# A change to a kernel

A Trainium2 kernel in raw Bass. Each change is traced through the code before it is run; then its result is given, and at the end why.

## The inputs

From the reference program:

~~~python
D_MODEL = 1024
BATCH = 1
SEQ = 256
DEPTH = 2
CHUNK = 64
N_META = 16
Q_BLOCK = 128
EPS = 1e-6
ROPE_THETA = 10000.0
RET_HEADS = 4
RET_QK_DIM = 128
RET_V_DIM = 128
RET_QK_W = RET_HEADS * RET_QK_DIM
RET_WIDTH = RET_HEADS * RET_V_DIM
MLA_HEADS = 4
MLA_NOPE = 128
MLA_ROPE = 64
MLA_V = 128
MLA_Q_RANK = 256
MLA_KV_RANK = 128
MLA_WIDTH = MLA_HEADS * MLA_V
MIX_WIDTH = RET_WIDTH + MLA_WIDTH
IN_SIZES = (RET_QK_W, RET_QK_W, RET_WIDTH, RET_WIDTH, MLA_Q_RANK, MLA_KV_RANK, MLA_ROPE)
D_IN = sum(IN_SIZES)
IN_SPLITS = tuple(int(s) for s in np.cumsum(IN_SIZES)[:-1])
D_FF = 3584
N_EXPERTS = 8
TOP_K = 2
N_DENSE = (DEPTH + 1) // 2
N_MOE = DEPTH // 2
kernel_name = "hybrid_retention_mla_moe_chunk_causal"
_drawn_inputs = setup_inputs
def setup_inputs(seed: int = 0) -> dict:
    key = jax.random.key(seed)
    ks = jax.random.split(key, 24)
    f32 = jnp.float32
    def nrm(k, shape, fan_in):
        return jax.random.normal(k, shape, f32) * (fan_in ** -0.5)
    def gain(k, shape):
        return 1.0 + 0.02 * jax.random.normal(k, shape, f32)
    return {
        "x": jax.random.normal(ks[0], (BATCH, SEQ, D_MODEL), f32),
        "meta_tokens": jax.random.normal(ks[1], (N_META, D_MODEL), f32),
        "attn_norm": gain(ks[2], (DEPTH, D_MODEL)),
        "w_in": nrm(ks[3], (DEPTH, D_MODEL, D_IN), D_MODEL),
        "q_norm": gain(ks[4], (DEPTH, MLA_Q_RANK)),
        "w_uq": nrm(ks[5], (DEPTH, MLA_Q_RANK, MLA_HEADS * (MLA_NOPE + MLA_ROPE)), MLA_Q_RANK),
        "kv_norm": gain(ks[6], (DEPTH, MLA_KV_RANK)),
        "w_ukv": nrm(ks[7], (DEPTH, MLA_KV_RANK, MLA_HEADS * (MLA_NOPE + MLA_V)), MLA_KV_RANK),
        "ret_out_gain": gain(ks[8], (DEPTH, RET_WIDTH)),
        "mla_out_gain": gain(ks[9], (DEPTH, MLA_WIDTH)),
        "w_out": nrm(ks[10], (DEPTH, MIX_WIDTH, D_MODEL), MIX_WIDTH),
        "ffn_norm": gain(ks[11], (DEPTH, D_MODEL)),
        "dense_w_gate": nrm(ks[12], (N_DENSE, D_MODEL, D_FF), D_MODEL),
        "dense_w_up": nrm(ks[13], (N_DENSE, D_MODEL, D_FF), D_MODEL),
        "dense_w_down": nrm(ks[14], (N_DENSE, D_FF, D_MODEL), D_FF),
        "router_w": nrm(ks[15], (N_MOE, D_MODEL, N_EXPERTS), D_MODEL),
        "moe_w_gate": nrm(ks[16], (N_MOE, N_EXPERTS, D_MODEL, D_FF), D_MODEL),
        "moe_w_up": nrm(ks[17], (N_MOE, N_EXPERTS, D_MODEL, D_FF), D_MODEL),
        "moe_w_down": nrm(ks[18], (N_MOE, N_EXPERTS, D_FF, D_MODEL), D_FF),
        "final_norm": gain(ks[19], (D_MODEL,)),
    }
def setup_inputs(seed=0):
    import zlib
    import numpy as np
    out = dict(_drawn_inputs(seed))
    spreads = {}
    factors = {'ret_out_gain': 4.641, 'final_norm': 8.163, 'q_norm': 3.572, 'ffn_norm': 3.396}
    for name, (base, spread) in spreads.items():
        noise = np.random.default_rng([zlib.crc32(name.encode()), seed]).standard_normal(out[name].shape)
        drawn = base * np.exp(spread * noise) if base else spread * noise
        out[name] = __import__('jax').numpy.asarray(drawn.astype(out[name].dtype))
    for name, factor in factors.items():
        out[name] = (out[name] * factor).astype(out[name].dtype)
    return out
~~~

## The kernel

This version passes the check below. Parts that the changes do not touch are left out, as marked.

~~~python
from contextlib import ExitStack
import numpy as np
import concourse.bass as bass
from concourse import mybir
F32 = mybir.dt.float32
F32R = mybir.dt.float32r
I32 = mybir.dt.int32
ALU = mybir.AluOpType
ACT = mybir.ActivationFunctionType
AX = mybir.AxisListType
P = 128
D = 1024
DK = D // P
META = 16
FRAMES = 256
# ... lines 16 to 20 left out
ROPE = 64
SCALE = (P + ROPE) ** -0.5
DFF = 3584
EXPERTS = 8
CAP = 128
# ... lines 26 to 45 left out
PASSES = ROUNDS * EXPERTS
SLOT_COLS = PASSES + 1
# ... lines 48 to 50 left out
C_ID = 4 * L
C_TRI, C_IOTA = C_ID + P, C_ID + 2 * P
# ... lines 53 to 89 left out
def build(nc, stream, h0, gains, router_w, fnorm, consts, out):
    with ExitStack() as ctx:
        def sb(name, shape, dt=F32):
            return ctx.enter_context(nc.sbuf_tensor(name, shape, dt))
        def sem(name):
            return ctx.enter_context(nc.semaphore(name))
# ... lines 96 to 99 left out
        sq = sb("sq", [P, 8 * L])
        sq3 = sq[:, :].rearrange("p (k t) -> p k t", k=8)
# ... lines 102 to 112 left out
        into_tokens = parts[:, 6 * D:6 * D + FRAMES]
        ae = parts[:, 2 * DK * CAP:4 * DK * CAP].rearrange("p (b n) -> p b n", b=4)
        ae_hi, ae_lo = [ae[:, 0, :], ae[:, 1, :]], [ae[:, 2, :], ae[:, 3, :]]
# ... lines 116 to 119 left out
        ones = sb("ones", [P, P])[:, :]
        warm = sb("warm", [P, 1])
        eps_sb = sb("eps_sb", [P, 1])
        nmx = sb("nmx", [P, HEADS, 3])
        sums = sb("sums", [P, HEADS, 3])
# ... lines 125 to 137 stand in the diff
            at[0] += n
            assert at[0] <= SCRATCH, at[0]
            return a
        def carve3(a, b):
            return carve(a * b).rearrange("p (a b) -> p a b", a=a)
# ... lines 143 to 145 left out
        qpe, kpe, ckv, cq = carve3(2, L), carve(L), carve(L), carve3(2, L)
# ... lines 147 to 149 left out
        std = carve3(HEADS, L)
        STx, STy = carve3(2, DECAY), carve3(2, L)
        at[0] = 0
# ... lines 153 to 159 stand in the diff
        graded = carve(512)
        route = carve3(EXPERTS, 2)
        nxt = carve(2)
        far = carve3(2, EXPERTS)
        logit, sel, gate = carve3(2, EXPERTS), carve3(2, EXPERTS), carve3(2, EXPERTS)
# ... lines 165 to 168 left out
        cnt = carve(4)
        fin = carve3(2, 4)
        res = carve3(2, D)
        dev_tok = carve3(2, 4)
# ... lines 173 to 180 left out
        bank = [ctx.enter_context(nc.psum_tensor(f"bank{i}", [P, 512], F32)) for i in range(8)]
        slot_in = [sem(f"slot_in{i}") for i in range(MOE_SLOTS)]
        direct_used, split_hi, split_lo, w_used = sem("direct_used"), sem("split_hi"), sem("split_lo"), sem("w_used")
        af_ready, mixf_ready, mix_hi = sem("af_ready"), sem("mixf_ready"), sem("mix_hi")
        first_in, first_hi, first_lo = [sem(f"first_in{u}") for u in range(2)], sem("first_hi"), sem("first_lo")
        half_summed = sem("half_summed")
        row_hi, row_ready, sq_summed, mla_read = sem("row_hi"), sem("row_ready"), sem("sq_summed"), sem("mla_read")
        eps_ready, mean_ready, mean_rooted = sem("eps_ready"), sem("mean_ready"), sem("mean_rooted")
        g_done, g_scaled, rg_scaled = sem("g_done"), sem("g_scaled"), sem("rg_scaled")
# ... lines 190 to 197 stand in the diff
        out_done, out_free = sem("out_done"), sem("out_free")
        rot_ready, rope_done = sem("rot_ready"), sem("rope_done")
        c_ready = sem("c_ready")
        sc_done, sc_free, p1_ready, exp_done, p2_ready = (
            sem("sc_done"), sem("sc_free"), sem("p1_ready"), sem("exp_done"), sem("p2_ready"))
        pt_done, pt_free, rs_done, decayed = sem("pt_done"), sem("pt_free"), sem("rs_done"), sem("decayed")
        silu_g, mix_ready, wo_done = sem("silu_g"), sem("mix_ready"), sem("wo_done")
        gu_done, silu_done, a_ready, d_done = sem("gu_done"), sem("silu_done"), sem("a_ready"), sem("d_done")
        link_sem = sem("vector_link")
        lg_done, sel_ready, pos_done = sem("lg_done"), sem("sel_ready"), sem("pos_done")
        gexp_in, gexp_out = sem("gexp_in"), sem("gexp_out")
# ... lines 209 to 215 stand in the diff
        table_set, table_out, slot_ready, pair_ready, slot_out, table_in = (
            sem("table_set"), sem("table_out"), sem("slot_ready"), sem("pair_ready"), sem("slot_out"), sem("table_in"))
        gates_ready, hn_out, rows_in, rows_set = sem("gates_ready"), sem("hn_out"), sem("rows_in"), sem("rows_set")
        acc_out, acc_in = sem("acc_out"), sem("acc_in")
        e_link = sem("expert_link")
        fsq, fstd, res_ready = sem("final_squares"), sem("final_std"), sem("res_ready")
        y_hi_ready, y_lo_ready, fin_eps, fin_scale = sem("y_hi_ready"), sem("y_lo_ready"), sem("fin_eps"), sem("fin_scale")
        graded_ready, last_half = sem("graded_ready"), sem("last_half")
        y_half = sem("y_half")
        def col(c, n=P):
            return c_sb[:, c:c + n]
        ident, tri = col(C_ID), col(C_TRI)
# ... lines 228 to 261 left out
        def _(sp):
            def load(n, cols=UNIT):
# ... lines 264 to 269 left out
                sp.dma_start(ring[:, n % SLOTS, 0:cols], stream[n, :, 0:cols]).then_inc(slot_in[n % SLOTS], 16)
            sp.dma_start(g_sb[:, :], gains).then_inc(gains_in, 16)
            def load_rows(q):
                sp.dma_start(hT[:, 2 * q:2 * q + 2, :], h0[:, 2 * q:2 * q + 2, :]).then_inc(x_in[q], 16)
            def load_half(u, j):
                c = slice(j * UNIT // 2, (j + 1) * UNIT // 2)
                sp.dma_start(ring[:, u, c], stream[u, :, c]).then_inc(slot_in[u] if j else first_in[u], 16)
# ... lines 277 to 285 left out
            sp.dma_start(c_sb[:, :], consts).then_inc(const_in, 16)
            sp.dma_start(rw_sb[:, :, :], router_w).then_inc(rw_in, 16)
            for n in range(3, MOE_AT):
                b = n - ATTN1_AT if n >= ATTN1_AT else n
                load(n, used_cols.get(b, UNIT) if b < ATTN_UNITS else UNIT)
                if n == ATTN1_AT + U_T2:
                    sp.wait_ge(rope_done, 2 * N_ROPES)
                    sp.dma_start(gain_row, fnorm[:, 1, :]).then_inc(gain_in, 16)
            def load_round(r):
                with sp.Fori(0, EXPERTS) as e:
                    it = r * EXPERTS + e
                    for m in range(FFN_UNITS):
                        if m == SLOTS:
                            sp.wait_ge(tok_free, 4)
                        before = SLOTS if 2 <= m < SLOTS else MOE_SLOTS
                        sp.wait_ge(split_lo, it * FFN_UNITS + (MOE_SPLIT + m - before + 1))
                        sp.dma_start(moe_slot(m), stream[e * FFN_UNITS + (MOE_AT + m), :, :]).then_inc(slot_in[m % MOE_SLOTS], 16)
            sp.wait_ge(direct_used, len(DIRECT_OF))
            load_round(0)
            sp.wait_ge(rounds_ready, 1)
            rounds = sp.value_load(rounds_sb[0:1, 0:1], min_val=1, max_val=2)
            with sp.If(rounds > 1):
                with sp.Fori(1, rounds) as r:
                    load_round(r)
            with sp.Else():
                sp.nop()
            sp.wait_ge(res_ready, 1)
# ... lines 313 to 320 stand in the diff
            nc.gpsimd.memset(ones, 1.0).then_inc(ones_set, 1)
            nc.gpsimd.memset(eps_sb[:], EPS).then_inc(ones_set, 1)
            nc.gpsimd.memset(nmx[:], 0.0).then_inc(ones_set, 1)
            nc.gpsimd.memset(sums[:], 1.0).then_inc(ones_set, 1)
            pool.wait_ge(gains_in, 16)
            pool.wait_ge(rw_in, 16)
# ... lines 327 to 352 stand in the diff
            for n in range(4):
                pool.indirect_dma_start(
                    out=slot_rows, out_offset=bass.IndirectOffsetOnAxis(ap=tok_slot[:, n:n + 1], axis=0),
                    in_=tok_pair[:, n, :], in_offset=None).then_inc(slot_out, 16)
            pool.wait_ge(slot_out, 64)
# ... lines 358 to 364 stand in the diff
            def rows_of(n):
                pool.indirect_dma_start(
                    out=x_rows, out_offset=None, in_=hn_rows,
                    in_offset=bass.IndirectOffsetOnAxis(ap=slot_sb[:, n, 0:1], axis=0),
                    bounds_check=FRAMES - 1, oob_is_err=False).then_inc(rows_in, 16)
            def add_rows(n):
                pool.indirect_dma_start(
                    out=acc_rows, out_offset=bass.IndirectOffsetOnAxis(ap=slot_sb[:, n, 0:1], axis=0),
                    in_=ye, in_offset=None, compute_op=ALU.add).then_inc(acc_out, 16)
            def passes(first):
                for n in range(first, first + EXPERTS):
# ... lines 376 to 382 stand in the diff
                pool.dma_start(acc[:, :, :], acc_rows[0:FRAMES, :].rearrange("(t p) d -> p t d", t=2)).then_inc(acc_in, 16)
            passes(0)
            pool.wait_ge(rounds_ready, 1)
# ... lines 386 to 392 left out
        def _(pe):
# ... lines 394 to 400 left out
            def mm(dst, lhsT, rhs, start, stop, inc=None):
                return release(nc.tensor.matmul(dst, lhsT, rhs, start=start, stop=stop), inc)
# ... lines 403 to 405 left out
            def mm3(dst, sta, mov, start, stop, inc=None):
                mm(dst, sta[0], mov[0], start, False)
                mm(dst, sta[1], mov[0], False, False)
                mm(dst, sta[0], mov[1], False, stop, inc)
            def keep_clock(count, b=6):
                for _ in range(count):
                    mm(bank[b][:, 0:P], ones, ones, True, True)
# ... lines 413 to 415 left out
            def attention(layer):
# ... lines 417 to 598 left out
                def wo(d, heads, last):
                    w = [x.rearrange("p (k c) -> p k c", k=DK)[:, :, (d % 2) * P:(d % 2 + 1) * P]
                         for x in split(pe, u0 + U_WO + d // 2)]
                    for k in heads:
                        if d == 0 and k < HEADS:
                            pe.wait_ge(mix_ready, 5 * layer + 2 + k)
                        m = [x[:, k % 4, p0:L] for x in (ret_parts if k < HEADS else mla_parts)[layer]]
                        inc = wo_done if last and k == 3 else mla_read if (d, k) == (DK - 1, DK - 1) else None
                        mm3(bank[(d + 4) % 8][:, p0:L], [x[:, k, :] for x in w], m, k == 4, last and k == 3, inc)
                    if last and d % 2:
                        used_up.append((w_used, 1))
                p0 = f0
                latent, retained = range(4, 8), range(4)
# ... lines 612 to 623 left out
                if layer == 0:
                    wo(6, latent, False)
                    wo(7, latent, False)
                    wo(6, retained, True)
                    wo(7, retained, True)
                else:
                    logits(0, 4)
# ... lines 631 to 638 stand in the diff
                if k0 == 0:
                    pe.wait_ge(rw_ready, 1)
                    pe.wait_ge(h_added, added + 4)
                for k in range(k0, k1):
                    pe.wait_ge(h_added, added + k + 1)
                    for t in range(2):
                        p0 = TILES[t][0]
                        mm(bank[6 + t][:, 0:EXPERTS], hT[:, k, p0:p0 + P], rw_gain[:, k, :],
                           k == 0, k == DK - 1, lg_done if t == 1 and k == DK - 1 else None)
            def turn_tokens(part):
                pe.wait_ge(h_added, added + (DK if part else 6))
# ... lines 650 to 691 left out
            def routing():
                pe.wait_ge(sel_ready, 1)
                pe.wait_ge(h_added, 16 + DK * CHUNKS)
# ... lines 695 to 703 stand in the diff
                    pe.wait_ge(gained_ready, 2 * half + 2)
                    for i in range(4):
                        d = 4 * half + i
                        for t in range(2):
                            mm(bank[7 - half][:, i * CAP:(i + 1) * CAP], res[:, t, d * P:(d + 1) * P],
# ... lines 709 to 711 left out
                pe.wait_ge(gwt_ready, 1)
                pe.wait_ge(tok_free, 4)
            def turn_rows(it):
                pe.wait_ge(rows_in, it * 16 + 16)
# ... lines 716 to 722 left out
            def scatter_last():
                for half in range(2):
                    c = slice(half * 512, (half + 1) * 512)
                    for t in range(2):
                        pe.wait_ge(y_hi_ready, half + 1)
                        mm(bank[2 * half + t][:, :], into_tokens[:, t * P:(t + 1) * P], y_hi[:, c], True, False)
                        pe.wait_ge(y_lo_ready, half + 1)
                        mm(bank[2 * half + t][:, :], into_tokens[:, t * P:(t + 1) * P], y_lo[:, c], False, True, sc_out)
            def expert(it, last=False):
                def ready(key):
                    m = MOE_SPLIT + MOE_ORDER.index(key)
                    pe.wait_ge(split_lo, it * FFN_UNITS + (m + 1))
                    return w_hi[:, m % HSLOTS, :], w_lo[:, m % HSLOTS, :]
                def into(kind, c):
                    dst = bank[(0 if kind == "g" else 2) + c % 2]
                    for i in range(2):
                        if (kind, c) == ("g", 0):
                            pe.wait_ge(xg_ready, it * 2 + i + 1)
# ... lines 741 to 747 left out
                def turn_hidden(c):
                    pe.wait_ge(e_af, it * MOE_CHUNKS + c + 1)
# ... lines 750 to 752 left out
                def down(c):
                    for i in range(2):
# ... lines 755 to 759 left out
                        if i == 0:
                            pe.wait_ge(e_a, it * MOE_CHUNKS + c + 1)
                        for ff in range(2):
                            f = 2 * i + ff
                            a = [x[c % 2][:, f * CAP:(f + 1) * CAP] for x in (ae_hi, ae_lo)]
                            for half in range(2):
                                end = c == MOE_CHUNKS - 1 and f == 3
                                mm3(bank[4 + half][:, :], a, [x[:, ff, half * 512:(half + 1) * 512] for x in w],
                                    c == 0 and f == 0, end, w_used if end and half == 1 else None)
                        if not (c == MOE_CHUNKS - 1 and i == 1):
# ... lines 770 to 785 stand in the diff
                    into("g", c)
                    turn_hidden(c - 1)
# ... lines 788 to 794 left out
            pe.wait_ge(ones_set, 4)
            keep_clock(21)
# ... lines 797 to 804 stand in the diff
            with pe.Fori(0, last) as it:
                expert(it)
# ... lines 807 to 809 left out
        def _(act):
            A = nc.scalar.activation
            def high(n):
                arrived(act, UNIT_OF[n])
                if n >= HSLOTS:
                    act.wait_ge(w_used, n - HSLOTS + 1)
                A(w_hi[:, n % HSLOTS, :], slot(UNIT_OF[n]), ACT.Copy).then_inc(split_hi, 1)
# ... lines 817 to 820 left out
            def row_high(n, k):
# ... lines 822 to 827 left out
                A(row(n, k)[0], hT[:, k, :], ACT.Copy, scale=row_gain(n, k)).then_inc(row_hi, 1)
            def row_square(k):
                A(sq3[:, k, :], hT[:, k, :], ACT.Square).then_inc(sq_ready, 1)
            def row_root(n):
                act.wait_ge(ms_done, n + 1)
                A(std[:, 3, :], norm_bank(n)[:, 0:L], ACT.Sqrt, bias=eps_sb[:, 0:1], scale=1.0 / D).then_inc(std_ready, 1)
# ... lines 834 to 848 left out
            def attention(layer):
# ... lines 850 to 857 left out
                def keep_square(name, dst, sq_dst):
                    s = src(name)
                    A(dst[:, first_of(name, layer):], s, ACT.Copy)
                    A(sq_dst[:, first_of(name, layer):], s, ACT.Square).then_inc(out_free, 1)
                def mean(name, dst, n):
                    A(dst, src(name), ACT.Copy, scale=1.0 / n).then_inc(out_free, 1)
                def root(name, dst, n):
                    A(dst[:, first_of(name, layer):], src(name), ACT.Sqrt, bias=eps_sb[:, 0:1], scale=1.0 / n).then_inc(out_free, 1)
                def keep_raw(name):
# ... lines 867 to 870 left out
                    half = ROPE // 2 if "pe" in name else P // 2
# ... lines 872 to 887 left out
                    A(STx[:, h % 2, :], x[:, 0:3 * P], ACT.Copy)
                    A(STy[0:META, h % 2, f0:L], y[0:META, f0:L], ACT.Copy).then_inc(pt_free, 1)
# ... lines 890 to 901 stand in the diff
                mean("scq", std[:, 1, :], QR)
                for name in ROPES[2:9]:
                    keep_raw(name)
# ... lines 905 to 912 stand in the diff
                    else:
                        keep_raw(name)
                for h in range(HEADS):
# ... lines 916 to 921 stand in the diff
                for h in range(HEADS):
                    keep(f"rT{h}", std[:, h, :])
# ... lines 924 to 928 left out
                for name in OUTS[OUTS.index("g0"):]:
# ... lines 930 to 952 left out
                    elif name == "sR":
                        high(b + 12)
                        act.wait_ge(rg_scaled, 2 * layer + 2)
                        A(rg[:, :, f0:L], rg[:, :, f0:L], ACT.Silu).then_inc(silu_g, 1)
# ... lines 957 to 959 left out
            def dense():
                for m, (kind, c) in enumerate(FFN_ORDER):
# ... lines 962 to 967 left out
                    if kind == "g":
                        act.wait_ge(g_scaled, c + 1)
                        A(sil_dense, sil_dense, ACT.Silu).then_inc(silu_done, 1)
            def turn_copies():
                def copy(n):
                    part, t = n // 2, n % 2
                    act.wait_ge(tok_done, n + 1)
# ... lines 975 to 999 stand in the diff
                def high_of(m):
                    n = MOE_SPLIT + m
                    act.wait_ge(slot_in[m % MOE_SLOTS], it * (16 * FFN_UNITS // MOE_SLOTS) + moe_arrivals(m))
                    act.wait_ge(w_used, it * FFN_UNITS + (n - HSLOTS + 1))
                    A(w_hi[:, n % HSLOTS, :], moe_slot(m), ACT.Copy).then_inc(split_hi, 1)
# ... lines 1005 to 1015 stand in the diff
                    if not final or m + HSLOTS < FFN_UNITS:
                        high_of(m + HSLOTS)
                    if (kind, i) == ("g", 1) and c:
# ... lines 1019 to 1024 stand in the diff
            high_half(0, 0)
            for k in range(DK):
# ... lines 1027 to 1041 left out
            high(SPLIT_OF[ATTN1_AT] + 2)
            attention(1)
            high(MOE_SPLIT - 1)
            high(MOE_SPLIT)
# ... lines 1046 to 1055 stand in the diff
            with act.Fori(0, last) as it:
                expert(it)
            expert(last, final=True)
            for half in range(2):
                act.wait_ge(y_half, half + 1)
                A(y_hi[:, half * 512:(half + 1) * 512], bank[4 + half][:, :], ACT.Copy,
                  scale=slot_gate[:, last + 1, :]).then_inc(y_hi_ready, 1)
                if half == 0:
                    A(warm[:, :], eps_sb[:, :], ACT.Sqrt)
            def square(n):
                half, t = n // 2, n % 2
                c = slice(half * 512, (half + 1) * 512)
                act.wait_ge(acc_added, n + 1)
                A(res[:, t, c], acc[:, t, c], ACT.Square, scale=D ** -0.5, accum_out=fin[:, t, half:half + 1]).then_inc(fsq, 1)
            square(0)
            square(1)
            for t in range(2):
                square(2 + t)
                act.wait_ge(fsq, 3 + t)
                act.wait_ge(fin_eps, t + 1)
                A(fin[:, t, 3:4], fin[:, t, 1:2], ACT.Sqrt, bias=fin[:, t, 2:3]).then_inc(fstd, 1)
# ... lines 1077 to 1082 stand in the diff
            chain = [0]
            def link(ins, inc=None):
                if inc is not None:
                    ins.then_inc(inc, 1)
                    dve.wait_ge(inc, 1)
                    return
                chain[0] += 1
                ins.then_inc(link_sem, 1)
                dve.wait_ge(link_sem, chain[0])
            def low(n):
                dve.wait_ge(split_hi, n + 1)
                V.tensor_tensor(w_lo[:, n % HSLOTS, :], slot(UNIT_OF[n]), w_hi[:, n % HSLOTS, :].bitcast(F32),
                                ALU.subtract).then_inc(split_lo, 1)
# ... lines 1096 to 1105 left out
            def half_squares(n):
                dve.wait_ge(sq_ready, n * DK + 4)
                V.tensor_tensor(sq3[:, 2:4, :], sq3[:, 0:2, :], sq3[:, 2:4, :], ALU.add).then_inc(half_summed, 1)
            def sum_squares(n):
# ... lines 1110 to 1113 left out
                V.tensor_tensor(sq3[:, 3, :], sq3[:, 2, :], sq3[:, 3, :], ALU.add).then_inc(sq_summed, 1)
# ... lines 1115 to 1117 left out
            def attention(layer):
# ... lines 1119 to 1195 left out
                V.tensor_tensor(std[:, 0:2, :], std[:, 0:2, :], std[:, 2:3, :].to_broadcast([P, 2, L]), ALU.add).then_inc(mean_ready, 1)
# ... lines 1197 to 1202 left out
                link(V.tensor_tensor(sin_r[:, :], sin_r[:, :], r_row[:, :], ALU.mult))
                rope(5)
                rope(6)
                rope(7)
# ... lines 1207 to 1219 stand in the diff
                    normalise(h)
                low(b + 9)
                low(b + 10)
                low(b + 11)
# ... lines 1224 to 1227 left out
                V.reciprocal(sq3[:, 0, f0:L], sq3[:, 0, f0:L]).then_inc(pack_ready, 1)
# ... lines 1229 to 1243 left out
                V.reciprocal(sq3[:, 2, f0:L], sq3[:, 2, f0:L]).then_inc(pack_ready, 1)
# ... lines 1245 to 1279 left out
            def gained(part):
                dve.wait_ge(gain_in, 16)
                s = slice(part * 512, (part + 1) * 512)
                for t in range(2):
                    dve.wait_ge(tok_free, 2 * part + t + 1)
                    V.tensor_tensor(res[:, t, s], acc[:, t, s], gain_row[:, s], ALU.mult).then_inc(gained_ready, 1)
            def dense():
                def add(c, ds):
                    for d in ds:
# ... lines 1289 to 1291 left out
                        V.tensor_tensor(hT[:, d, :], hT[:, d, :], bank[4 + d % 4][:, 0:L], ALU.add).then_inc(h_added, 1)
# ... lines 1293 to 1319 left out
            def routing():
# ... lines 1321 to 1327 left out
                earlier = col(C_LOW, E * E).rearrange("p (a b) -> p a b", a=E).unsqueeze(1).to_broadcast([P, 2, E, E])
                ca, cb = [x.rearrange("p (t a) b -> p t a b", t=2) for x in (cmp_a, cmp_b)]
                V.tensor_tensor(ca, la, lb, ALU.is_gt)
                link(V.tensor_tensor(cb, la, lb, ALU.is_equal))
                link(V.tensor_tensor(cb, cb, earlier, ALU.mult))
# ... lines 1333 to 1370 stand in the diff
                for i, oh in ((0, oh1), (1, oh2)):
                    link(V.tensor_tensor(placed, oh, place, ALU.mult))
                    link(V.tensor_reduce(slot_f[:, :, i:i + 1], placed, axis=AX.X, op=ALU.add))
                link(V.tensor_scalar(slot_up, slot_f, float(CAP * SLOT_COLS), float(EXPERTS - CAP * SLOT_COLS), ALU.is_ge, ALU.mult))
                V.tensor_tensor(tok_slot[:, :].rearrange("p (t i) -> p t i", t=2), slot_f, slot_up, ALU.add).then_inc(slot_ready, 1)
                dve.wait_ge(gexp_out, 1)
                link(V.tensor_scalar(v12[:, :, 3:4], v12[:, :, 2:3], 1.0, None, ALU.add))
# ... lines 1378 to 1383 stand in the diff
                for j in range(2):
                    dve.wait_ge(e_xhi, n * 2 + j + 1)
                    d = slice(4 * j, 4 * j + 4)
                    V.tensor_tensor(x_lo[:, d, :], bank[7 - j][:, :].rearrange("p (a b) -> p a b", a=4),
                                    x_hi[:, d, :].bitcast(F32), ALU.subtract).then_inc(xg_ready, 1)
            def add_out(j):
                dve.wait_ge(sc_out, j + 1)
                half, t = j // 2, j % 2
                a = acc[:, t, half * 512:(half + 1) * 512]
                V.tensor_tensor(a, a, bank[j][:, :], ALU.add).then_inc(acc_added, 1)
            def expert(it, final=False):
                def low_of(m):
                    n = MOE_SPLIT + m
                    dve.wait_ge(split_hi, it * FFN_UNITS + (n + 1))
                    V.tensor_tensor(w_lo[:, n % HSLOTS, :], moe_slot(m), w_hi[:, n % HSLOTS, :].bitcast(F32),
                                    ALU.subtract).then_inc(split_lo, 1)
                def hidden(c):
                    dve.wait_ge(e_ahi, it * MOE_CHUNKS + c + 1)
                    V.tensor_tensor(ae_lo[c % 2], bank[6 if c < MOE_CHUNKS - 1 else 3][:, :], ae_hi[c % 2].bitcast(F32),
                                    ALU.subtract).then_inc(e_a, 1)
# ... lines 1404 to 1410 stand in the diff
                    if not final or m + HSLOTS < FFN_UNITS:
                        low_of(m + HSLOTS)
                    if (kind, i) == ("g", 1) and c:
# ... lines 1414 to 1432 left out
            low(SPLIT_OF[ATTN1_AT] + 1)
            half_squares(2)
            sum_squares(2)
            low(SPLIT_OF[ATTN1_AT] + 2)
            attention(1)
            routing()
            dve.wait_ge(rounds_ready, 1)
            last = dve.value_load(rounds_sb[0:1, 1:2], min_val=EXPERTS - 1, max_val=PASSES - 1)
            with dve.Fori(0, last) as it:
                expert(it)
            expert(last, final=True)
            def y_low(half):
                c = slice(half * 512, (half + 1) * 512)
                dve.wait_ge(y_hi_ready, half + 1)
# ... lines 1447 to 1449 left out
            dve.wait_ge(acc_in, 16)
            dve.wait_ge(fn_in, 16)
# ... lines 1452 to 1461 stand in the diff
                dve.wait_ge(fstd, t + 1)
                V.reciprocal(fin[:, t, 3:4], fin[:, t, 3:4]).then_inc(fin_scale, 1)
                dve.wait_ge(fin_scale, t + 1)
                c = slice(0, 512 if t else D)
# ... lines 1466 to 1502 left out
def kernel(**inputs):
# ... lines 1504 to 1512 left out
    for layer in range(2):
        at = 0 if layer == 0 else ATTN1_AT
        rq, rk, rv, rg, cq, ckv, kr = _np.split(x["w_in"][layer], [512, 1024, 1536, 2048, 2304, 2432], axis=1)
# ... lines 1516 to 1560 left out
~~~

## The check

Each version is built for the chip and then run in the instruction-level simulator with its race detector on. The run must end, and the outputs must be finite and agree with the reference within bounds. A version can fail by a data race, a semaphore race, a deadlock, NaN or inf, wrong values, a read of memory that it has not written, or a refusal by the build. The simulator fills memory that was never written with NaN and refuses most reads of bytes that still belong to an earlier tile.

## Change 1, to the kernel above

~~~diff
--- before.py
+++ after.py
@@ -125,13 +125,14 @@
         rounds_sb = sb("rounds_sb", [P, 2], I32)
         r_row = sb("r_row", [P, L])
         cos_r, sin_r = sb("cos_r", [P, L]), sb("sin_r", [P, L])
-        slot_sb = sb("slot_sb", [P, SLOT_COLS, 2], I32)
+        slot_sb = sb("slot_sb", [P, SLOT_COLS, 3], I32)
         slot_gate = sb("slot_gate", [P, SLOT_COLS + 1, 1])
-        tok_pair = sb("tok_pair", [P, 4, 2], I32)
+        slot_norm = sb("slot_norm", [P, SLOT_COLS, 1])
+        tok_pair = sb("tok_pair", [P, 4, 3], I32)
         tok_slot = sb("tok_slot", [P, 4], I32)
         hn_rows = nc.dram_tensor("hn_rows", (FRAMES, D), F32).ap()
         acc_rows = nc.dram_tensor("acc_rows", (FRAMES + CAP, D), F32).ap()
-        slot_rows = nc.dram_tensor("slot_rows", (P * SLOT_COLS, 2), I32).ap()
+        slot_rows = nc.dram_tensor("slot_rows", (P * SLOT_COLS, 3), I32).ap()
         at = [0]
         def carve(n):
             a = scratch[:, at[0]:at[0] + n]
@@ -153,7 +154,6 @@
         a_dense, sil_dense = carve3(2, L), carve3(2, L)
         at[0] = 0
         acc = carve3(2, D)
-        hn_tok = carve3(2, D)
         sil_moe, a_moe = carve(512), carve(512)
         ye = carve(D)
         G, G_last = carve3(2, CAP), carve3(2, CAP)
@@ -190,8 +190,7 @@
         a_hi_ready = sem("a_hi_ready")
         const_in, fn_in, out_stored = sem("const_in"), sem("fn_in"), sem("out_stored")
         x_in, gains_in, rw_in = [sem(f"x_in{q}") for q in range(4)], sem("gains_in"), sem("rw_in")
-        gain_in, rw_ready, tok_sum, tok_std, tokhn_ready = (
-            sem("gain_in"), sem("rw_ready"), sem("tok_sum"), sem("tok_std"), sem("tokhn_ready"))
+        gain_in, rw_ready, tok_sum, tok_std = sem("gain_in"), sem("rw_ready"), sem("tok_sum"), sem("tok_std")
         pack_ready, tok_square, gained_ready = sem("pack_ready"), sem("tok_square"), sem("gained_ready")
         ones_set = sem("ones_set")
         sq_ready, ms_done, std_ready, h_added = sem("sq_ready"), sem("ms_done"), sem("std_ready"), sem("h_added")
@@ -209,7 +208,7 @@
         tok_done, tok_free = sem("tok_done"), sem("tok_free")
         rounds_ready = sem("rounds_ready")
         e_gu, e_silu, e_a = sem("e_gu"), sem("e_silu"), sem("e_a")
-        e_af, at_done, e_ahi, e_xhi, r_ready = sem("e_af"), sem("at_done"), sem("e_ahi"), sem("e_xhi"), sem("r_ready")
+        e_af, at_done, e_ahi, e_xhi, total_done = sem("e_af"), sem("at_done"), sem("e_ahi"), sem("e_xhi"), sem("total_done")
         ye_ready, sc_out, acc_added = sem("ye_ready"), sem("sc_out"), sem("acc_added")
         gwt_done, gwt_ready, g_ready, gt_done, xg_ready = (
             sem("gwt_done"), sem("gwt_ready"), sem("g_ready"), sem("gt_done"), sem("xg_ready"))
@@ -313,8 +312,6 @@
             sp.dma_start(out[0:P, :], res[:, 0, :]).then_inc(out_stored, 16)
             sp.wait_ge(res_ready, 2)
             sp.dma_start(out[P:2 * P, 0:512], res[:, 1, 0:512]).then_inc(out_stored, 16)
-            sp.wait_ge(last_half, 1)
-            sp.dma_start(out[P:2 * P, 512:D], res[:, 1, 512:D]).then_inc(out_stored, 16)
             sp.wait_ge(out_stored, 48)
         @block.gpsimd
         def _(pool):
@@ -327,26 +324,22 @@
             g = g_sb[:, G_FFN + DK:G_FFN + 2 * DK].unsqueeze(2).to_broadcast([P, DK, EXPERTS])
             nc.gpsimd.tensor_tensor(rw_gain[:, :, :], rw_sb[:, :, :], g, ALU.mult).then_inc(rw_ready, 1)
             nc.gpsimd.iota(slot_sb[:, :, 0:1], [[0, SLOT_COLS]], base=FRAMES, channel_multiplier=1).then_inc(table_set, 1)
-            nc.gpsimd.memset(slot_sb[:, :, 1:2], 0).then_inc(table_set, 1)
+            nc.gpsimd.memset(slot_sb[:, :, 1:3], 0).then_inc(table_set, 1)
             for t in range(2):
                 nc.gpsimd.iota(tok_pair[:, 2 * t:2 * t + 2, 0:1], [[0, 2]], base=t * P, channel_multiplier=1).then_inc(table_set, 1)
             nc.gpsimd.memset(slot_gate[:, 0:1, :], 0.0).then_inc(table_set, 1)
-            pool.wait_ge(table_set, 5)
-            slots = slot_rows.rearrange("(c n) two -> c n two", c=P)
+            nc.gpsimd.memset(slot_norm[:, 0:1, :], 1.0).then_inc(table_set, 1)
+            pool.wait_ge(table_set, 6)
+            slots = slot_rows.rearrange("(c n) w -> c n w", c=P)
             pool.dma_start(slots, slot_sb[:, :, :]).then_inc(table_out, 16)
             pool.wait_ge(const_in, 16)
             pool.dma_start(acc_rows[FRAMES:FRAMES + CAP, :], c_sb[:, 0:D]).then_inc(acc_out, 16)
             pool.wait_ge(gain_in, 16)
-            pool.wait_ge(tok_free, 4)
+            pool.wait_ge(tok_free, 2)
             nc.gpsimd.memset(x_rows, 0.0).then_inc(rows_set, 1)
             pool.dma_start(fn_sb, fnorm[:, 0, :]).then_inc(fn_in, 16)
             pool.wait_ge(gained_ready, 4)
-            pool.wait_ge(r_ready, 1)
-            for t in range(2):
-                nc.gpsimd.tensor_tensor(hn_tok[:, t, :], res[:, t, :], dev_tok[:, t, 3:4].to_broadcast([P, D]),
-                                        ALU.mult).then_inc(tokhn_ready, 1)
-            pool.wait_ge(tokhn_ready, 2)
-            pool.dma_start(hn_rows.rearrange("(t p) d -> p t d", t=2), hn_tok[:, :, :]).then_inc(hn_out, 16)
+            pool.dma_start(hn_rows.rearrange("(t p) d -> p t d", t=2), res[:, :, :]).then_inc(hn_out, 16)
             pool.wait_ge(table_out, 16)
             pool.wait_ge(slot_ready, 1)
             pool.wait_ge(pair_ready, 1)
@@ -358,7 +351,8 @@
             pool.dma_start(slot_sb[:, :, :], slots).then_inc(table_in, 16)
             pool.wait_ge(table_in, 16)
             nc.gpsimd.tensor_copy(slot_gate[:, 1:SLOT_COLS + 1, :], slot_sb[:, :, 1:2].bitcast(F32)).then_inc(gates_ready, 1)
-            pool.wait_ge(gates_ready, 1)
+            nc.gpsimd.tensor_copy(slot_norm[:, 1:SLOT_COLS, :], slot_sb[:, 1:SLOT_COLS, 2:3].bitcast(F32)).then_inc(gates_ready, 1)
+            pool.wait_ge(gates_ready, 2)
             pool.dma_start(acc_rows[0:FRAMES, :].rearrange("(t p) d -> p t d", t=2), acc[:, :, :]).then_inc(acc_out, 16)
             pool.wait_ge(rows_set, 1)
             pool.wait_ge(hn_out, 16)
@@ -376,7 +370,7 @@
                     pool.wait_ge(gt_done, 2 * n + 2)
                     rows_of(n + 1)
                     if n:
-                        pool.wait_ge(ye_ready, n + 1)
+                        pool.wait_ge(ye_ready, n)
                         add_rows(n - 1)
             def take_back(count):
                 pool.wait_ge(acc_out, 32 + 16 * (count - 1))
@@ -631,8 +625,10 @@
                     wo(6, [*latent, *retained], True)
                     turn_tokens(0)
                     logits(4, 6)
-                    wo(7, [*latent, *retained], True)
-                    logits(6, 8)
+                    wo(7, latent, False)
+                    logits(6, 7)
+                    wo(7, retained, True)
+                    logits(7, 8)
                     turn_tokens(1)
             added = 8 + DK * CHUNKS
             def logits(k0, k1):
@@ -695,9 +691,9 @@
                 b = bank[2]
                 mm(b[:, 0:8], tri, sel[:, 0, :], True, True)
                 mm(b[:, 8:16], ones, sel[:, 0, :], True, False)
-                mm(b[:, 8:16], tri, sel[:, 1, :], False, True)
-                mm(b[:, 16:24], ones, sel[:, 0, :], True, False)
-                mm(b[:, 16:24], ones, sel[:, 1, :], False, True, pos_done)
+                mm(b[:, 8:16], tri, sel[:, 1, :], False, True, pos_done)
+                mm(bank[3][:, 0:8], ones, sel[:, 0, :], True, False)
+                mm(bank[3][:, 0:8], ones, sel[:, 1, :], False, True, total_done)
             def gather_first():
                 pe.wait_ge(g_ready, 1)
                 for half in range(2):
@@ -770,16 +766,15 @@
                             used_up.append((w_used, 1))
                 def down_by_halves():
                     c = MOE_CHUNKS - 1
-                    w = [None, None]
                     pe.wait_ge(e_a, it * MOE_CHUNKS + c + 1)
-                    for half in range(2):
-                        for f in range(4):
-                            i = f // 2
-                            if half == 0 and f % 2 == 0:
-                                w[i] = [x.rearrange("p (f n) -> p f n", f=2) for x in ready(("d", c, i))]
-                            a = [x[c % 2][:, f * CAP:(f + 1) * CAP] for x in (ae_hi, ae_lo)]
-                            mm3(bank[4 + half][:, :], a, [x[:, f % 2, half * 512:(half + 1) * 512] for x in w[i]],
-                                False, f == 3, y_half if f == 3 else None)
+                    for i in range(2):
+                        w = [x.rearrange("p (f n) -> p f n", f=2) for x in ready(("d", c, i))]
+                        for half in range(2):
+                            for ff in range(2):
+                                f = 2 * i + ff
+                                a = [x[c % 2][:, f * CAP:(f + 1) * CAP] for x in (ae_hi, ae_lo)]
+                                mm3(bank[4 + half][:, :], a, [x[:, ff, half * 512:(half + 1) * 512] for x in w],
+                                    False, f == 3, y_half if f == 3 else None)
                 into("g", 0)
                 into("u", 0)
                 for c in range(1, MOE_CHUNKS):
@@ -797,8 +792,9 @@
             attention(0)
             dense()
             attention(1)
+            keep_clock(5, 3)
             routing()
-            keep_clock(4, 3)
+            keep_clock(2, 6)
             gather_first()
             pe.wait_ge(rounds_ready, 1)
             last = pe.value_load(rounds_sb[0:1, 1:2], min_val=EXPERTS - 1, max_val=PASSES - 1)
@@ -890,12 +886,12 @@
                 act.wait_ge(sq_summed, 2 * layer + 1)
                 keep_square("ckv", ckv, sq3[:, 0, :])
                 keep_raw("kpe")
+                keep_square("cq0", cq[:, 0, :], sq3[:, 1, :])
+                keep_square("cq1", cq[:, 1, :], sq3[:, 2, :])
                 row_root(2 * layer)
                 act.wait_ge(std_ready, 2 * layer + 1)
                 A(std[:, 2, :], std[:, 3, :], ACT.Square, scale=EPS ** 0.5).then_inc(eps_ready, 1)
                 high(b + 3)
-                keep_square("cq0", cq[:, 0, :], sq3[:, 1, :])
-                keep_square("cq1", cq[:, 1, :], sq3[:, 2, :])
                 high(b + 4)
                 keep_raw("q0")
                 mean("sckv", std[:, 0, :], KVR)
@@ -905,8 +901,8 @@
                     if name == "q1":
                         act.wait_ge(mean_ready, layer + 1)
                         A(std[:, 0:2, :], std[:, 0:2, :], ACT.Sqrt).then_inc(mean_rooted, 1)
-                    if name in ("q1", "q3", "k3"):
-                        high(b + 5 + ["q1", "q3", "k3"].index(name))
+                    if name in ("q1", "q3"):
+                        high(b + 5 + ["q1", "q3"].index(name))
                 for name in OUTS[OUTS.index("qn0"):OUTS.index("kn0")]:
                     if name[1] == "n":
                         keep(name, qn[:, int(name[-1]), :])
@@ -916,6 +912,7 @@
                     keep(f"kn{h}", kn[:, h, :])
                 for t, (_, rows) in enumerate(TILES):
                     keep(f"v{t}", vm[0:rows, t, :], rows, 512)
+                high(b + 7)
                 high(b + 8)
                 exps(0)
                 exps(1)
@@ -975,25 +972,27 @@
                     A(acc[:, t, part * 512:(part + 1) * 512], bank[4 * part + t][:, :], ACT.Copy).then_inc(tok_free, 1)
                 def square(n):
                     part, t = n // 2, n % 2
-                    act.wait_ge(tok_free, n + 1)
-                    A(sq[:, n * 512:(n + 1) * 512], acc[:, t, part * 512:(part + 1) * 512], ACT.Square,
+                    act.wait_ge(tok_done, n + 1)
+                    A(sq[:, n * 512:(n + 1) * 512], bank[4 * part + t][:, :], ACT.Square,
                       accum_out=dev_tok[:, t, part:part + 1]).then_inc(tok_square, 1)
-                for part in range(2):
-                    for n in (0, 1):
-                        copy(2 * part + n)
-                    for n in (0, 1):
-                        square(2 * part + n)
-                    if part == 0:
-                        A(warm[:, :], eps_sb[:, :], ACT.Sqrt)
+                copy(0)
+                copy(1)
+                square(0)
+                square(1)
+                A(warm[:, :], eps_sb[:, :], ACT.Sqrt)
+                square(2)
+                square(3)
+                copy(2)
                 act.wait_ge(tok_sum, 1)
                 A(dev_tok[:, :, 2:3], dev_tok[:, :, 2:3], ACT.Sqrt, bias=eps_sb[:, 0:1], scale=1.0 / D).then_inc(tok_std, 1)
+                copy(3)
             def scatter_copy(it):
                 act.wait_ge(w_used, it * FFN_UNITS + MOE_SPLIT)
                 act.wait_ge(acc_out, it * 16 + 16)
                 A(ye[:, 0:512], bank[4][:, :], ACT.Copy, scale=slot_gate[:, it, :])
                 A(ye[:, 512:1024], bank[5][:, :], ACT.Copy, scale=slot_gate[:, it, :]).then_inc(ye_ready, 1)
-            def take(n, halves=range(2)):
-                for j in halves:
+            def take(n):
+                for j in range(2):
                     act.wait_ge(gt_done, n * 2 + j + 1)
                     A(x_hi[:, 4 * j:4 * j + 4, :], bank[7 - j][:, :].rearrange("p (a b) -> p a b", a=4), ACT.Copy).then_inc(e_xhi, 1)
             def expert(it, final=False):
@@ -1005,11 +1004,10 @@
                 def hidden(c):
                     act.wait_ge(at_done, it * MOE_CHUNKS + c + 1)
                     A(ae_hi[c % 2], bank[6 if c < MOE_CHUNKS - 1 else 3][:, :], ACT.Copy).then_inc(e_ahi, 1)
-                scatter_copy(it)
                 for m, (kind, c, i) in enumerate(MOE_ORDER):
                     if (kind, i) == ("u", 1):
                         act.wait_ge(e_gu, it * MOE_CHUNKS + c + 1)
-                        A(sil_moe, bank[c % 2][:, :], ACT.Silu).then_inc(e_silu, 1)
+                        A(sil_moe, bank[c % 2][:, :], ACT.Silu, scale=slot_norm[:, it, :]).then_inc(e_silu, 1)
                     last = (kind, c, i) == ("d", MOE_CHUNKS - 2, 0)
                     if last:
                         hidden(c + 1)
@@ -1019,6 +1017,8 @@
                         hidden(c - 1)
                     if last and not final:
                         take(it + 1)
+                if not final:
+                    scatter_copy(it + 1)
             act.wait_ge(ones_set, 4)
             A(warm[:, :], eps_sb[:, :], ACT.Sqrt)
             act.wait_ge(gains_in, 16)
@@ -1046,10 +1046,9 @@
             high(MOE_SPLIT + 1)
             turn_copies()
             high(MOE_SPLIT + 2)
-            take(0, (0,))
+            take(0)
             act.wait_ge(gexp_in, 1)
             A(v12[:, :, 2:3], v12[:, :, 2:3], ACT.Exp).then_inc(gexp_out, 1)
-            take(0, (1,))
             A(warm[:, :], eps_sb[:, :], ACT.Silu)
             act.wait_ge(rounds_ready, 1)
             last = act.value_load(rounds_sb[0:1, 1:2], min_val=EXPERTS - 1, max_val=PASSES - 1)
@@ -1077,6 +1076,8 @@
             act.wait_ge(graded_ready, 1)
             act.wait_ge(fin_scale, 2)
             A(res[:, 1, 512:D], graded, ACT.Copy, scale=fin[:, 1, 3:4]).then_inc(last_half, 1)
+            act.wait_ge(last_half, 1)
+            act.dma_start(out[P:2 * P, 512:D], res[:, 1, 512:D]).then_inc(out_stored, 16)
         @block.vector
         def _(dve):
             V = nc.vector
@@ -1207,13 +1208,12 @@
                 for r in range(8, N_ROPES):
                     rope(r)
                 low(b + 6)
-                low(b + 7)
                 dve.wait_ge(ones_set, 4)
                 arrived(dve, u0 + U_T1)
                 for h in range(HEADS - 1):
                     mask_max(h)
-                    if h == 1:
-                        low(b + 8)
+                    if h < 2:
+                        low(b + 7 + h)
                 normalise(0)
                 mask_max(HEADS - 1)
                 for h in range(1, HEADS):
@@ -1333,38 +1333,39 @@
                 link(V.tensor_tensor(ca, ca, cb, ALU.add))
                 link(V.tensor_reduce(rank, ca, axis=AX.X, op=ALU.add))
                 link(V.tensor_scalar(sel, rank, 2.0, None, ALU.is_lt), sel_ready)
+                dve.wait_ge(tok_square, 4)
+                V.tensor_tensor(dev_tok[:, :, 2:3], dev_tok[:, :, 0:1], dev_tok[:, :, 1:2], ALU.add).then_inc(tok_sum, 1)
                 V.tensor_scalar(far, sel, -4096.0, 4096.0, ALU.mult, ALU.add)
                 V.tensor_scalar(oh1, rank, 0.0, None, ALU.is_equal)
                 link(V.tensor_scalar(oh2, rank, 1.0, None, ALU.is_equal))
-                dve.wait_ge(tok_square, 4)
-                V.tensor_tensor(dev_tok[:, :, 2:3], dev_tok[:, :, 0:1], dev_tok[:, :, 1:2], ALU.add).then_inc(tok_sum, 1)
-                gained(1)
                 dve.wait_ge(pos_done, 1)
                 for t in range(2):
                     x = V.tensor_tensor(route[:, 0:E, t], far[:, t, :], bank[2][:, t * E:(t + 1) * E], ALU.add)
                 link(x)
                 dve.wait_ge(tok_std, 1)
-                link(V.reciprocal(dev_tok[:, :, 3:4], dev_tok[:, :, 2:3]), r_ready)
+                link(V.reciprocal(dev_tok[:, :, 3:4], dev_tok[:, :, 2:3]))
                 for t in range(2):
                     x = V.tensor_scalar(G[:, t, :], col(C_IOTA, CAP), route[:, 0, t:t + 1], dev_tok[:, t, 3:4],
                                         ALU.is_equal, ALU.mult)
                 x.then_inc(g_ready, 1)
-                link(V.tensor_reduce(cnt[:, 0:1], bank[2][:, 16:24], axis=AX.X, op=ALU.max))
+                dve.wait_ge(total_done, 1)
+                link(V.tensor_reduce(cnt[:, 0:1], bank[3][:, 0:8], axis=AX.X, op=ALU.max))
                 link(V.tensor_scalar(cnt[:, 1:2], cnt[:, 0:1], float(CAP), -float(CAP), ALU.is_gt, ALU.mult))
                 link(V.tensor_scalar(nxt, route[:, EXPERTS - 1, :], cnt[:, 1:2], None, ALU.add))
                 for t in range(2):
                     x = V.tensor_scalar(G_last[:, t, :], col(C_IOTA, CAP), nxt[:, t:t + 1], None, ALU.is_equal)
                 x.then_inc(g_ready, 1)
+                gained(1)
                 V.tensor_scalar(rounds_sb[:, 1:2], cnt[:, 1:2], -EXPERTS / CAP, EXPERTS - 1.0, ALU.mult, ALU.add)
                 V.tensor_scalar(rounds_sb[:, 0:1], cnt[:, 0:1], float(CAP), 1.0, ALU.is_gt, ALU.add).then_inc(rounds_ready, 1)
+                dve.wait_ge(gwt_done, 1)
+                V.tensor_copy(into_tokens, bank[3][:, 0:FRAMES]).then_inc(gwt_ready, 1)
+                take(0)
                 for i, oh in ((0, oh1), (1, oh2)):
                     link(V.tensor_tensor(gate, oh, logit, ALU.mult))
                     link(V.tensor_reduce(v12[:, :, i:i + 1], gate, axis=AX.X, op=ALU.add))
                 link(V.tensor_tensor(v12[:, :, 2:3], v12[:, :, 1:2], v12[:, :, 0:1], ALU.subtract))
                 V.tensor_tensor(v12[:, :, 2:3], v12[:, :, 2:3], dev_tok[:, :, 3:4], ALU.mult).then_inc(gexp_in, 1)
-                dve.wait_ge(gwt_done, 1)
-                V.tensor_copy(into_tokens, bank[3][:, 0:FRAMES]).then_inc(gwt_ready, 1)
-                take(0)
                 low(MOE_SPLIT + 2)
                 link(V.scalar_tensor_tensor(out=place, in0=route[:, 0:E, 0:2].rearrange("p e t -> p t e"), scalar=float(SLOT_COLS),
                                        in1=col(C_IOTA, E).unsqueeze(1).to_broadcast([P, 2, E]), op0=ALU.mult, op1=ALU.add))
@@ -1378,6 +1379,9 @@
                 link(V.reciprocal(v12[:, :, 3:4], v12[:, :, 3:4]))
                 link(V.tensor_tensor(v12[:, :, 2:3], v12[:, :, 2:3], v12[:, :, 3:4], ALU.mult))
                 pair_gate = tok_pair[:, :, 1:2].bitcast(F32).rearrange("p (t i) n -> p t i n", t=2)
+                pair_norm = tok_pair[:, :, 2:3].bitcast(F32).rearrange("p (t i) n -> p t i n", t=2)
+                for i in range(2):
+                    V.tensor_copy(pair_norm[:, :, i, :], dev_tok[:, :, 3:4])
                 V.tensor_copy(pair_gate[:, :, 0, :], v12[:, :, 3:4])
                 V.tensor_copy(pair_gate[:, :, 1, :], v12[:, :, 2:3]).then_inc(pair_ready, 1)
             def take(n):
@@ -1404,7 +1408,8 @@
                 for m, (kind, c, i) in enumerate(MOE_ORDER):
                     if (kind, i) == ("u", 1):
                         dve.wait_ge(e_silu, it * MOE_CHUNKS + c + 1)
-                        V.tensor_tensor(a_moe, bank[2 + c % 2][:, :], sil_moe, ALU.mult).then_inc(e_af, 1)
+                        V.scalar_tensor_tensor(out=a_moe, in0=bank[2 + c % 2][:, :], scalar=slot_norm[:, it, :], in1=sil_moe,
+                                               op0=ALU.mult, op1=ALU.mult).then_inc(e_af, 1)
                     last = (kind, c, i) == ("d", MOE_CHUNKS - 2, 0)
                     if last:
                         hidden(c + 1)
@@ -1452,10 +1457,10 @@
             add_out(0)
             y_low(1)
             add_out(1)
+            add_out(2)
+            add_out(3)
             dve.wait_ge(fsq, 2)
             V.tensor_scalar(fin[:, :, 2:3], fin[:, :, 0:1], EPS, None, ALU.add).then_inc(fin_eps, 2)
-            add_out(2)
-            add_out(3)
             dve.wait_ge(acc_added, 4)
             V.tensor_tensor(graded, acc[:, 1, 512:D], fn_sb[:, 512:D], ALU.mult).then_inc(graded_ready, 1)
             for t in range(2):
~~~

### Trace

1. Hunks in order.
- `slot_sb`, `tok_pair`, `slot_rows` widen from 2 to 3 words; new `slot_norm` [P, 17, 1].
- `hn_tok`, `tokhn_ready` and `r_ready` go; `total_done` comes.
- SP loses the store of the last half of `res`; ACT issues it.
- Pool: one memset covers words 1:3 of `slot_sb`; a new memset of `slot_norm[:, 0:1]`; `table_set` 6; the `x_rows` memset waits `tok_free` 2 instead of 4; `hn_rows` takes `res`; second copy on `gates_ready`; `ye_ready` n+1 becomes n.
- PE: `wo(7)` is split around `logits(6, 7)`; totals move to bank 3; `down_by_halves` is reordered; `keep_clock` moves.
- ACT: cq squares come earlier; `high(b + 7)` comes later; `turn_copies` squares read PSUM; `scatter_copy` moves to the expert's end; Silu takes a scale; `take(0)` is whole.
- DVE: `low(b + 7)` comes later; routing is reordered; `pair_norm` is written; the up product takes a scalar; `add_out(2)` and `add_out(3)` come earlier.

2. Table arithmetic. `hn_rows` now holds gained rows without the norm. For expert 0, `G` multiplies by `dev_tok[:, t, 3:4]`, so its norm must be 1: `memset(slot_norm[:, 0:1, :], 1.0)`. Columns 1..16 come from word 2 of the table. A first-round slot is pos*17+e; an overflow slot adds 8-128*17, which gives column e+8. Trip 1 reads column 1, trip 8 column 8, trip 15 column 15. Both Silu(norm*g) and norm*u are right. An empty slot has norm 0 and yields 0. The values agree.

3. `scatter_copy` count. In expert(it), ACT ends with `scatter_copy(it + 1)`, so `ye_ready` is 1 after expert 0. Pool at n=1 waits 1, at n=7 waits 7, at n=15 waits 15. Its wait `acc_out` 16n+16 at n=1 is 32 (the rows from `c_sb` and initial rows); at n=2 it is 48, after `add_rows(0)`. `w_used` names the end of the previous expert, which PE reaches because the splits and `hidden` were issued before. Does PE overwrite bank 4 early? `down(0)` waits `e_a`, which follows ACT's later Silu and `hidden`, behind the scatter on its FIFO. The lines at 755-759 are left out; the printed waits suffice.

4. `slot_norm[:, 0]`: who orders the memset before the first reads? The readers in trip 0 are ACT's `scale=slot_norm[:, it, :]` and DVE's `scalar=slot_norm[:, it, :]`, for chunk 0. The writer is Pool. The memset increments `table_set`, whose only printed wait is Pool's `pool.wait_ge(table_set, 6)`. Later Pool signals could carry the order: `table_out`, `acc_out`, `rows_set`, `fn_in`, `hn_out`, `slot_out`, `table_in`, `gates_ready`, `rows_in`, `acc_in`.

5. Each one in turn. ACT waits `acc_out` only in `scatter_copy`. Before the change `scatter_copy(it)` opened expert 0 with `acc_out` 16, which also covered `slot_gate[:, 0]`; now the first such wait stands after all of expert 0's Silus. DVE waits `fn_in` and `acc_in` only after the experts. PE waits `rows_in` in `turn_rows`; row set 1 is taken by ACT at `("d", MOE_CHUNKS - 2, 0)`, long after chunk 0's Silu. ACT's `e_gu` chain goes back to `xg_ready`, `e_xhi`, `gt_done`, `g_ready`, all PE, ACT and DVE.

6. Do Pool's earlier signals help? `ones_set` and `rw_ready` are incremented by instructions before the new memset, so a wait on them proves nothing about a later one. `rounds_ready` is DVE's. No printed path leads from the memset to the two reads. The Trainium skill's overview states that engines run in parallel and synchronise only through semaphores. In time the memset is early, so the value would be 1.0, but nothing orders it. Columns 1 and up are covered: `gates_ready` 2, then the gather, `rows_in`, PE.

7. `x_rows` memset at `tok_free` 2. PE can then still run `wo(7, retained)`, which reads `ret_parts`. Does `x_rows` share those bytes? Its definition is left out; this stays open. It is not in `sq[:, 0:2048]` by the older order either, since `square(2)` and `square(3)` formerly ran after `tok_free` 4 as well.

8. Bank 3. `keep_clock(5, 3)` and the totals write it after `attention(1)`, where `wo(7)` used bank (7+4)%8 = 3. `turn_tokens(1)` waits `h_added, added + DK`, so DVE has read it. DVE reads the totals after `total_done`, before the second `g_ready`; the transposed `G_last` for `into_tokens` can only follow that. `keep_clock(2, 6)` comes after `sel_ready`, so the logits are read. Closed.

9. Routing cycles. `copy(3)` waits `tok_sum`; DVE gives it after `tok_square` 4 and before `gained(1)`, which waits `tok_free` 4. ACT's `take(0)` comes wholly before `gexp_in`, and DVE's `take(0)` comes before giving it. PE's half 1 needs `gained_ready` 4, given before DVE waits `gwt_done`. No cycle.

10. `high(b + 7)` after the v copies. Would kn or v need that split? DVE's `low(b + 6)` comes after every rope, the query rope of `w_uq` included, so `w_uq` is not split b+6. After `high(b + 12)` the next printed one for layer 1 is `MOE_SPLIT - 1`, which matches 14 split units with both up-projections used directly. The map itself is left out; nothing printed shows a cycle.

11. Tail. `down_by_halves` still gives `y_half` at f=3 for half 0, then half 1. `add_out(2)` needs `y_hi_ready` 2, which ACT gives before any square; `fsq` 2 needs `acc_added` 1 and 2. No cycle. `out_stored` 48 is the total of three stores; ACT waits `last_half` before its own.

12. Operands. The up product has one PSUM tensor, one SBUF tensor and an SBUF pointer scalar, all from partition 0. That keeps to one PSUM tensor input. `pair_norm` copies precede the `pair_ready` increment on DVE's queue.

13. Ranking. The certain finding is step 6: the `slot_norm` column 0 memset on Pool against ACT's first Silu, then DVE's first scaled product, with the `acc_out` wait that stood there moved away. It holds on every schedule where the detector judges by semaphores. Step 7 is only possible. The forecast is a data race in SBUF.

Verdict before the run: it fails with a data race (chance of passing: 30 in 100).

### Result

The version failed with a data race.

~~~text
RaceCondition: Single-core race (core 0)
READ(slot_norm) without proper synchronization with prior op WRITE(slot_norm) which is Pool instruction #16, but this READ is only synchronized with Pool instructions through #10.
Prior Instruction I-1059 :  PL Memset out=[dt.float32@slot_norm_set:[[17, 128], [1, 1]]] mode=Const constant=1065353216  update:S[table_set]++1
Current Instruction I-7727 : ACT Activation out=[dt.float32@scratch_set+2048:[[13632, 128], [1, 512]]] in=[dt.float32@bank0_set:[[512, 128], [1, 512]], 0, dt.float32@slot_norm_set:R[Activation_tmp_7725][[17, 128], [1, 1]], 0] func=ActivationFunctionType.Silu  update:S[e_silu]++1
~~~

## Trying a fix

Steps 4 to 6 found this. Pool instruction #16 is the memset of `slot_norm[:, 0:1, :]`; I-7727 is ACT's Silu with that scale, ordered only through Pool #10. ACT needs a `table_set` 6 wait before its loop; `e_silu` then carries the order to DVE.

~~~diff
--- before.py
+++ after.py
@@ -1051,4 +1051,5 @@
             A(v12[:, :, 2:3], v12[:, :, 2:3], ACT.Exp).then_inc(gexp_out, 1)
             A(warm[:, :], eps_sb[:, :], ACT.Silu)
+            act.wait_ge(table_set, 6)
             act.wait_ge(rounds_ready, 1)
             last = act.value_load(rounds_sb[0:1, 1:2], min_val=EXPERTS - 1, max_val=PASSES - 1)
~~~

All six `table_set` increments come from Pool, the last from the `slot_norm` memset, so the count of 6 orders it before every Silu, and DVE's scaled product follows `e_silu`. Pool gives these signals before it waits for any routing work, so no cycle arises. Later columns stand behind `acc_out` 32. The remaining risk is a second fault in later experts or the tail, or wrong overlap through left-out views such as `x_rows`. Chance of passing: 76 in 100.

The patched version passed the check.

The run confirms that one `table_set` 6 wait on ACT closes the race, and that `e_silu` carries the order to DVE; it was not run on a chip. The patch cures the fault, gives up no part of the change, and adds no DVE wait. "before every Silu" is false: the Silus of `attention` and `dense` precede the wait; it covers those of `expert`.

## Why change 1 failed

The deciding rule is the one in the Trainium skill's overview: engines synchronise only through semaphores. Before the change, `scatter_copy(it)` opened `expert` on ACT with a wait on `acc_out`, and Pool issues both DMAs that first raise that count after its own `table_set` wait. The change moved that wait behind the Silus of expert 0 and gave those Silus a new read of `slot_norm[:, 0]`, so no semaphore path led from its memset to them. On a chip the memset is issued long before the read and probably lands, but nothing guarantees it; not run.

The trace in hindsight. Steps 4 to 6 decided it, and hold.

Step 3 is false in "Its wait `acc_out` 16n+16", said of Pool: that wait is ACT's, in `scatter_copy`; Pool's in `take_back` is `32 + 16 * (count - 1)`.

Step 7 is unsupported in "It is not in `sq[:, 0:2048]` by the older order either": the old `square(2)` waited only for `tok_free` 3, though it stood behind `copy(3)` on ACT's queue, and `square(3)` waited for 4. Those two squares write `sq` columns 1024 to 2047, so they say nothing of 0 to 1023. The doubt over the `x_rows` memset at `tok_free` 2 is settled for the simulator: the patched version keeps it and passed.

Step 10 rests on a unit map that is left out, and its "14 split units" is a guess. Step 8's account of the transposed `G_last` rests on left-out lines.

To carry over. When a change adds a read of a buffer that another engine initialises once, or moves a wait later past such a read, trace a semaphore path from that very write to the reader; a wait on an earlier instruction of the writer's queue does not cover it.
